# A change to a kernel

A Trainium2 kernel in Tile. Each change is traced through the code before it is run; then its result is given, and at the end why.

## The inputs

From the reference program:

~~~python
D_MODEL = 1024
BATCH = 1
SEQ = 512
DEPTH = 2
CTX_LEN = 256
GRID_W = 64
EPS = 1e-6
N_MOD = 6
N_HEADS = 8
N_KV_HEADS = 2
GQA_GROUP = N_HEADS // N_KV_HEADS
HEAD_DIM = 64
WINDOW = 128
ATTN_BLOCK = 128
ATTN_W = N_HEADS * HEAD_DIM
KV_W = N_KV_HEADS * HEAD_DIM
ROPE_BASE = 10000.0
ROPE_FREQS = HEAD_DIM // 4
POOL_SIZES = (2, 4, 8, 16)
POOL_GROUP_W = 64
POOL_W = len(POOL_SIZES) * POOL_GROUP_W
SGU_CHUNK = 128
SGU_GROUPS = 4
SGU_W = 256
SGU_GROUP_W = SGU_W // SGU_GROUPS
N_BRANCH = 3
Q_OFF = 0
K_OFF = Q_OFF + ATTN_W
V_OFF = K_OFF + KV_W
POOL_OFF = V_OFF + KV_W
SGU_U_OFF = POOL_OFF + POOL_W
SGU_V_OFF = SGU_U_OFF + SGU_W
GATE_OFF = SGU_V_OFF + SGU_W
IN_W = GATE_OFF + N_BRANCH * D_MODEL
PEER_HEADS = 8
PEER_KEYS = 128
PEER_EXPERTS = PEER_KEYS * PEER_KEYS
PEER_KEY_DIM = 256
PEER_HALF = PEER_KEY_DIM // 2
PEER_TOPK = 16
PEER_BLOCK = 128
kernel_name = "hybrid_dit_window_attn_pool_sgu_peer"
_drawn_inputs = setup_inputs
def setup_inputs(seed: int = 0) -> dict:
    key = jax.random.key(seed)
    ks = jax.random.split(key, 24)
    nrm = jax.random.normal
    f32 = jnp.float32
    L, D = DEPTH, D_MODEL
    return {
        "x": nrm(ks[0], (BATCH, SEQ, D), f32),
        "c": nrm(ks[1], (BATCH, D), f32),
        "ctx": nrm(ks[2], (BATCH, CTX_LEN, D), f32),
        "c_ctx": nrm(ks[3], (D,), f32),
        "w_mod": nrm(ks[4], (L, D, N_MOD * D), f32) * (0.5 * D ** -0.5),
        "b_mod": 0.02 * nrm(ks[5], (L, N_MOD * D), f32),
        "g_mix": 1.0 + 0.02 * nrm(ks[6], (L, D), f32),
        "g_ffn": 1.0 + 0.02 * nrm(ks[7], (L, D), f32),
        "w_in": nrm(ks[8], (L, D, IN_W), f32) * D ** -0.5,
        "attn_sink": 0.5 * nrm(ks[9], (L, N_HEADS), f32),
        "pool_w": nrm(ks[10], (L, len(POOL_SIZES), POOL_GROUP_W, POOL_GROUP_W), f32) * POOL_GROUP_W ** -0.5,
        "pool_scale": 1.0 + 0.02 * nrm(ks[11], (L, POOL_W), f32),
        "sgu_w": nrm(ks[12], (L, SGU_GROUPS, SGU_CHUNK, SGU_CHUNK), f32) * SGU_CHUNK ** -0.5,
        "sgu_b": 1.0 + 0.02 * nrm(ks[13], (L, SGU_GROUPS, SGU_CHUNK), f32),
        "w_br_attn": nrm(ks[14], (L, ATTN_W, D), f32) * ATTN_W ** -0.5,
        "w_br_pool": nrm(ks[15], (L, POOL_W, D), f32) * POOL_W ** -0.5,
        "w_br_sgu": nrm(ks[16], (L, SGU_W, D), f32) * SGU_W ** -0.5,
        "w_out": nrm(ks[17], (L, D, D), f32) * D ** -0.5,
        "peer_wq": nrm(ks[18], (L, D, PEER_HEADS * PEER_KEY_DIM), f32) * D ** -0.5,
        "peer_subkeys": nrm(ks[19], (L, PEER_HEADS, 2, PEER_KEYS, PEER_HALF), f32) * PEER_HALF ** -0.5,
        "peer_u": nrm(ks[20], (L, PEER_EXPERTS, D), f32) * D ** -0.5,
        "peer_v": 0.5 * nrm(ks[21], (L, PEER_EXPERTS, D), f32),
        "g_final": 1.0 + 0.02 * nrm(ks[22], (D,), f32),
    }
def setup_inputs(seed=0):
    import zlib
    import numpy as np
    out = dict(_drawn_inputs(seed))
    spreads = {}
    factors = {'g_mix': 4.432,
     'g_ffn': 25.352,
     'attn_sink': 8.0,
     'pool_scale': 5.971,
     'sgu_b': 19.228,
     'g_final': 8.028}
    for name, (base, spread) in spreads.items():
        noise = np.random.default_rng([zlib.crc32(name.encode()), seed]).standard_normal(out[name].shape)
        drawn = base * np.exp(spread * noise) if base else spread * noise
        out[name] = jnp.asarray(drawn.astype(out[name].dtype))
    for name, factor in factors.items():
        out[name] = (out[name] * factor).astype(out[name].dtype)
    return out
~~~

## The kernel

This version passes the check below. Parts that the changes do not touch are left out, as marked.

~~~python
from contextlib import ExitStack
import numpy as np
import concourse.bass as bass
import concourse.tile as tile
from concourse import mybir
from concourse._compat import with_exitstack
F32 = mybir.dt.float32
F32R = mybir.dt.float32r
F16 = mybir.dt.float16
I32 = mybir.dt.int32
U32 = mybir.dt.uint32
AF = mybir.ActivationFunctionType
ALU = mybir.AluOpType
AX = mybir.AxisListType
PSUM = bass.MemoryType.PSUM
DRAM = bass.MemoryType.DRAM
P = 128
D = 1024
NCH = D // P
SEQ = 512
CTX = 256
DEPTH = 2
EPS = 1e-6
NEG = -1e30
FLOW = -3.0e38
NM = 48
NEXP = P * P
SHUF = [(i + 16) % 32 for i in range(32)]
SLOTS = 128
NCAND = 136
GT = 32
GI = 4
GATHERED = (0, 128)
BRANCHES = ((2, "wbrS", 2), (1, "wbrP", 2), (0, "wbrA", 4))
RESIDENT = (40, 48)
RAW = ((3, 3), (3, 3))
class Background:
    def __init__(self):
        self.jobs = []
        self.busy = False
        self.in_order = True
    def add(self, gen, rate):
        job = [gen, rate, 0.0]
        self.jobs.append(job)
        return job
    def step(self, job):
        self.busy = True
        if next(job[0], self) is self:
            self.jobs.remove(job)
        self.busy = False
    def tick(self):
        if self.busy:
            return
        for job in list(self.jobs):
            job[2] += job[1]
            while job[2] >= 1.0 and job in self.jobs:
                job[2] -= 1.0
                self.step(job)
    def drain(self, job):
        while job in self.jobs:
            self.step(job)
@with_exitstack
def tile_backbone(ctx: ExitStack, tc: tile.TileContext, A, out, dbg=None):
    nc = tc.nc
    pe, dve, act, pool, sp = nc.tensor, nc.vector, nc.scalar, nc.gpsimd, nc.sync
    cp = ctx.enter_context(tc.tile_pool(name="const", bufs=1))
    dr = ctx.enter_context(tc.tile_pool(name="scratch", bufs=1, space=DRAM))
    bg = Background()
    A["vf"] = A["v"].rearrange("l i j d -> (l i j) d")
    def const(name, shape, dt, src):
        t = cp.tile(shape, dt, name=name)
        sp.dma_start(t, src)
        return t
    ident = const("ident", [P, P], F32, A["k_ident"])
    identR = cp.tile([P, P], F32R, name="identR")
    dve.tensor_copy(identR, ident)
    mask = cp.tile([P, 384], F32R, name="mask")
    with tc.tile_pool(name="tmp", bufs=1) as tmp:
        mask32 = tmp.tile([P, 384], F32, name="mask32")
        sp.dma_start(mask32, A["k_mask"])
        dve.tensor_copy(mask, mask32)
    io2 = cp.tile([P, P, 2], F16, name="io2")
    pool.iota(io2, pattern=[[1, P], [0, 2]], base=0, channel_multiplier=0, allow_small_or_imprecise_dtypes=True)
    io8 = cp.tile([P, 16, 8], F16, name="io8")
    pool.iota(io8, pattern=[[1, 16], [0, 8]], base=0, channel_multiplier=0, allow_small_or_imprecise_dtypes=True)
    ones = cp.tile([P, 1], F32, name="ones")
    dve.memset(ones, 1.0)
    onesR = cp.tile([P, P], F32R, name="onesR")
    dve.tensor_copy(onesR, ones.to_broadcast([P, P]))
    xT = cp.tile([P, NCH, SEQ], F32, name="xT")
    kcz = cp.tile([P, 2, 2, CTX], F32R, name="kcz")
    dve.memset(kcz.rearrange("p a b t -> p (a b t)").bitcast(F32), 0.0)
    vc = cp.tile([P, 2, P], F32, name="vc")
    gains = const("gains", [P, 5, NCH], F32, A["gains"])
    mod = [cp.tile([P, 2, NM], F32, name=f"mod{l}") for l in range(DEPTH)]
    bm = const("bm", [P, DEPTH, NM], F32, A["bmod"])
    cD = dr.tile([P, NCH, CTX], F32, name="cD")
    ctx_right = ExitStack()
    def load_silu(pl):
        silu = pl.tile([P, 2, D], F32, name="silu", tag="silu", bufs=1)
        sp.dma_start(silu, bass.AP(tensor=A["cond"].tensor, offset=A["cond"].offset, ap=[[0, P], [1, 2 * D]]))
        act.activation(silu, silu, AF.Silu)
        return silu
    cols_in_order = [False]
    def mod_cols(pl, tag, bufs, silu, l, o, conds):
        w = pl.tile([P, D], F32, name="wm", tag=tag, bufs=bufs)
        sp.dma_start(w, A["wmodT"][l, o])
        for cd in conds:
            j = w if cd == conds[-1] else pl.tile([P, D], F32, name="mj", tag="mj", bufs=1)
            ins = dve.tensor_tensor_reduce(out=j, in0=w, in1=silu[:, cd], op0=ALU.mult, op1=ALU.add, scale=1.0,
                                           scalar=bm[:, l, o:o + 1], accum_out=mod[l][:, cd, o:o + 1])
            if l > 0 and bg.busy and cols_in_order[0]:
                tc.keep_in_program_order(ins)
            yield
    def mod_finish(l, cd, part):
        m = mod[l][:, cd]
        if part == 1:
            dve.scalar_tensor_tensor(m[:, 8:16], m[:, 8:16], 1.0, gains[:, l], op0=ALU.add, op1=ALU.mult)
        else:
            dve.tensor_scalar(m[:, 16:24], m[:, 16:24], 0.5, None, op0=ALU.mult)
            dve.scalar_tensor_tensor(m[:, 32:40], m[:, 32:40], 1.0, gains[:, 2 + l], op0=ALU.add, op1=ALU.mult)
    def mods_pe(pl, ps, l, conds):
        for g in range(4):
            o = 8 + 2 * g
            w = pl.tile([P, NCH, 256], F32, name="wmn", tag="wmn", bufs=2)
            sp.dma_start(w, A["wmodN"][g])
            p = ps.tile([P, 256], F32, name="pmod", tag="mm")
            for c in range(NCH):
                pe.matmul(p[:2], conds[:, c], w[:, c], start=c == 0, stop=c == NCH - 1)
            r = pl.tile([2, 256], F32, name="rmod", tag="rmod", bufs=2)
            act.copy(r, p[:2])
            t = ps.tile([P, 2, 2], F32, name="tmod", tag="po", bufs=1)
            for k in range(2):
                pe.transpose(t[:, k], r[:, k * P:(k + 1) * P], ident[:2, :2])
            dve.tensor_tensor(mod[l][:, :, o:o + 2], t.rearrange("p k c -> p c k"),
                              bm[:, l:l + 1, o:o + 2].to_broadcast([P, 2, 2]), op=ALU.add)
            yield
    def mods(pl, tag, bufs, silu, l, cols, conds):
        for o in cols:
            yield from mod_cols(pl, tag, bufs, silu, l, o, conds)
        for cd in conds:
            mod_finish(l, cd, 1 if cols[0] < 16 else 2)
    turn = [0.0, 0.5]
    rawp = [None, 0, 0]
    def raw_pool(es, bufs, parts=2):
        rawp[:] = [es.enter_context(tc.tile_pool(name="wr", bufs=1)), bufs, parts]
    def sub_engine():
        turn[0] += turn[1]
        if turn[0] >= 1.0:
            turn[0] -= 1.0
            return dve
        return pool
    def load_split(src, n, own):
        raw = rawp[0].tile([P, n], F32, name="wraw", tag="wraw", bufs=rawp[1])
        sp.dma_start(raw, src)
        hp_, bufs = (own, 1) if own else (rawp[0], rawp[2])
        hi = hp_.tile([P, n], F32R, name="whi", tag="whi", bufs=bufs)
        lo = hp_.tile([P, n], F32R, name="wlo", tag="wlo", bufs=bufs)
        act.copy(hi, raw)
        sub_engine().tensor_tensor(lo, raw, hi.bitcast(F32), op=ALU.subtract)
        return hi, lo
    class Weights:
        def __init__(self, srcs, ahead=1, own=None):
            self.srcs = list(srcs)
            self.own = own
            self.ahead = ahead
            self.ready = [load_split(*self.srcs.pop(0), own) for _ in range(ahead)]
        def take(self):
            while self.srcs and len(self.ready) <= self.ahead:
                self.ready.append(load_split(*self.srcs.pop(0), self.own))
            got = self.ready.pop(0)
            bg.tick()
            return got
    def split(hi, lo, src):
        act.copy(hi, src)
        dve.tensor_tensor(lo, src, hi.bitcast(F32), op=ALU.subtract)
    def mm3(ps, wh, wl, xh, xl):
        n = len(wh)
        for i in range(n):
            pe.matmul(ps, wh[i], xh[i], start=i == 0, stop=False)
            pe.matmul(ps, wh[i], xl[i], start=False, stop=False)
        for i in range(n):
            pe.matmul(ps, wl[i], xh[i], start=False, stop=i == n - 1)
    def chunks(t, n=NCH, w=P):
        return [t[:, i * w:(i + 1) * w] for i in range(n)]
    def rsqrt(r, v, wk, n):
        y = wk.tile([P, n], F32, name="nr", tag="nr", bufs=2)
        t = wk.tile([P, n], F32, name="nt", tag="nt", bufs=2)
        dve.tensor_scalar(t.bitcast(I32), v.bitcast(I32), 1, None, op0=ALU.arith_shift_right)
        dve.tensor_scalar(y.bitcast(I32), t.bitcast(I32), -1.0, float(0x5F3759DF), op0=ALU.mult, op1=ALU.add)
        for i in range(3):
            dve.scalar_tensor_tensor(t, y, -0.5, y, op0=ALU.mult, op1=ALU.mult)
            dve.tensor_tensor(t, t, v, op=ALU.mult)
            dve.scalar_tensor_tensor(r if i == 2 else y, t, 1.5, y, op0=ALU.add, op1=ALU.mult)
    class Norm:
        def __init__(self, name, T, v, wk, tags, bufs):
            self.nb = T // P
            self.T, self.v, self.wk, self.tags, self.bufs = T, v[:, :self.nb], wk, tags, bufs
            self.r = cp.tile([P, self.nb], F32, name=f"rms{name}")
            self.n = 0
            self.sums = []
        def add(self, x):
            i = self.n % 4
            q = self.wk.tile([P, self.T], F32, name="nsq", tag=self.tags[i > 0], bufs=self.bufs[i > 0])
            act.activation(q, x, AF.Square)
            if i == 0:
                self.sums.append(q)
            elif self.n < NCH - 1:
                (dve if self.n > 3 else pool).tensor_tensor(self.sums[-1], self.sums[-1], q, op=ALU.add)
            else:
                self.sums.append(q)
            self.n += 1
            if self.n == NCH - 1:
                dve.tensor_tensor(self.sums[1], self.sums[1], self.sums[0], op=ALU.add)
            if self.n == NCH:
                for i in (1, 2):
                    for b in range(self.nb):
                        pe.matmul(self.v[:, b:b + 1], self.sums[i][:, b * P:(b + 1) * P], ones, start=i == 1 and b == 0,
                                  stop=i == 2 and b == self.nb - 1)
                dve.tensor_scalar(self.r, self.v, 1.0 / D, EPS, op0=ALU.mult, op1=ALU.add)
                rsqrt(self.r, self.r, self.wk, self.nb)
    def norm(name, x, T, wk, ps, tags, bufs):
        n = Norm(name, T, ps.tile([P, 512], F32, name="nv", tag="mm"), wk, tags, bufs)
        for c in x:
            n.add(c)
        return n.r
    def rstd_bc(r, T, wk, ps, nt):
        nb = T // P
        rh = wk.tile([P, nb], F32R, name="nrh", tag="nrh", bufs=1)
        rl = wk.tile([P, nb], F32, name="nrl", tag="nrl", bufs=1)
        dve.tensor_copy(rh, r)
        dve.tensor_tensor(rl, r, rh.bitcast(F32), op=ALU.subtract)
        dh, dl = (wk.tile([P, nb, P], F32R, name="ndg", tag="at", bufs=nt) for _ in range(2))
# ... lines 234 to 236 left out
        bc = ps.tile([P, T], F32, name="nbc", tag="mm")
        pe.matmul(bc, onesR, dh.rearrange("p b t -> p (b t)"), start=True, stop=False)
        pe.matmul(bc, onesR, dl.rearrange("p b t -> p (b t)"), start=False, stop=True)
        return bc
    def modulate(x, T, r, m, base, hp, wk, ps, nt, into=None):
        bc = rstd_bc(r, T, wk, ps, nt)
        h = None
        if into is None:
            h = hp.tile([P, 2, NCH, T], F32R, name="h", tag="h", bufs=1)
            into = parts(h)
        for c in range(NCH):
            t = wk.tile([P, T], F32, name="nx", tag="at", bufs=nt)
            dve.scalar_tensor_tensor(t, x[c], m[:, base + 8 + c:base + 9 + c], bc, op0=ALU.mult, op1=ALU.mult)
            sh = m[:, base + c:base + c + 1]
            if c % 4 == 1:
                act.activation(t, t, AF.Identity, bias=sh)
                act.copy(into[0][c], t)
                pool.tensor_tensor(into[1][c], t, into[0][c].bitcast(F32), op=ALU.subtract)
            else:
                act.activation(into[0][c], t, AF.Identity, bias=sh)
                dve.scalar_tensor_tensor(into[1][c], t, sh, into[0][c].bitcast(F32), op0=ALU.add, op1=ALU.subtract)
        return h
    def parts(h):
        return [h[:, 0, c] for c in range(NCH)], [h[:, 1, c] for c in range(NCH)]
    def proj(ps, ws, hh, hl, T):
        wh, wl = ws.take()
        p = ps.tile([P, T], F32, name="pj", tag="mm")
        mm3(p, chunks(wh), chunks(wl), hh, hl)
        return p
    def zero_padded(kz, src):
        for k in range(2):
            r = slice(64 * k, 64 * k + 64)
            split(kz[r, k, 0], kz[r, k, 1], src[r])
    def values(ps, l, hh, hl, nb, vN, gv):
        nv = P if gv is None else 384
        pt = []
        for _ in range(nb // 2):
            pc = ps.tile([P, 1024], F32, name="pvv", tag="pc", bufs=2)
            pt += [pc[:, :nv], pc[:, 512:512 + nv]]
        for c2 in range(NCH // 2):
            cc = slice(2 * c2, 2 * c2 + 2)
            raw = rawp[0].tile([P, 2, nv], F32, name="wvr", tag="wraw", bufs=rawp[1])
            sp.dma_start(raw, A["wvs"][l][:, cc, :nv])
            wh = rawp[0].tile([P, 2, nv], F32R, name="wvh", tag="whi", bufs=rawp[2])
            wl = rawp[0].tile([P, 2, nv], F32R, name="wvl", tag="wlo", bufs=rawp[2])
            split(wh, wl, raw)
            for k in range(2):
                c = 2 * c2 + k
                for b in range(nb):
                    s = slice(b * P, (b + 1) * P)
                    pe.matmul(pt[b], hh[c][:, s], wh[:, k], start=c == 0, stop=False)
                    pe.matmul(pt[b], hl[c][:, s], wh[:, k], start=False, stop=False)
                    pe.matmul(pt[b], hh[c][:, s], wl[:, k], start=False, stop=c == NCH - 1)
        for b in range(nb):
            act.copy(vN[:, b], pt[b][:, :P])
            if gv is not None:
                act.activation(gv[:, b], pt[b][:, P:], AF.Gelu_apprx_tanh)
    def ctx_keys_values(l, x, pl, ps, nt):
        h = pl.tile([P, 2, NCH, CTX], F32R, name="hc", tag="mg", bufs=1)
        hh, hl = parts(h)
        modulate(x, CTX, norm("c1", x, CTX, pl, ps, ("rs", "tt"), (2, 3)), mod[l][:, 1], 0, None, pl, ps, nt, into=(hh, hl))
        kc = pl.tile([P, CTX], F32, name="kc", tag="rs", bufs=2)
        act.copy(kc, proj(ps, Weights([(A["winT"][l, 0], D)]), hh, hl, CTX))
        zero_padded(kcz, kc)
        values(ps, l, hh, hl, 2, vc, None)
    def mixer(l, x, r, lat, ps, start=None, clear=None, after_attention=None, finish=None):
        T = SEQ if lat else CTX
        nb = T // P
        m = mod[l][:, 0 if lat else 1]
        with ExitStack() as es:
            raw_pool(es, 3, 2 if lat else 3)
            pl = es.enter_context(tc.tile_pool(name="mx", bufs=1))
            NAT = 4
            h = modulate([x[:, c] for c in range(NCH)], T, r, m, 0, pl, pl, ps, NAT)
            hh, hl = parts(h)
            if start is not None:
                start(pl, ps)
            def wbr(br, wn, nk):
                return [s_ for o in range(NCH) for s_ in ((A["winT"][l, 9 + br * NCH + o], D), (A[wn][l, o], nk * P))]
# ... lines 316 to 319 left out
            vN = pl.tile([P, nb, P], F32, name="vN") if lat else vc
            uv = pl.tile([P, 2, 2 * T], F32, name="uv", tag="yF")
            u = uv[:, 0].rearrange("p (i t) -> p i t", i=2)
            gv = uv[:, 1].rearrange("p (b c) -> p b c", b=nb)
            values(ps, l, hh, hl, nb, vN, gv)
            for i in range(2):
                act.activation(u[:, i], proj(ps, ws, hh, hl, T), AF.Gelu_apprx_tanh)
            vs = pl.tile([P, nb], F32, name="vs")
            for b in range(nb):
                j = pl.tile([P, 256], F32, name="vj", tag="rs", bufs=2)
# ... lines 330 to 335 left out
            sw = pl.tile([P, 4, P], F32, name="sw")
            sp.dma_start(sw, A["sguT"][l])
            sb = pl.tile([P, 2, P], F32, name="sb")
# ... lines 339 to 342 left out
            pw = pl.tile([P, 2, P], F32, name="pw")
# ... lines 344 to 346 left out
                    sp.dma_start(pw[64 * k:64 * k + 64, i, 64 * k:64 * k + 64], A["poolw"][l, 2 * i + k])
            psc = pl.tile([P, 2], F32, name="psc")
            sp.dma_start(psc, A["pscale"][l])
            yp = pl.tile([P, 2, 2, T], F32R, name="yp", tag="yp")
            W = T + 16
            means = []
            for i in range(2):
                z = pl.tile([P, W], F32, name="z", tag="at", bufs=NAT)
                pool.memset(z[:, :8], 0.0)
                pool.memset(z[:, 8 + T:], 0.0)
                act.copy(z[:, 8:8 + T], proj(ps, ws, hh, hl, T))
                inv = pl.tile([P, T], F32, name="inv", tag="tt", bufs=3)
                sp.dma_start(inv, A["k_invl" if lat else "k_invc"][:, i])
                prev, s = z, 1
                for lev in range(2 * i + 2):
                    nxt = pl.tile([P, W], F32, name="zw", tag="at", bufs=NAT)
# ... lines 363 to 375 left out
                d = pl.tile([P, T], F32, name="pd", tag="rs", bufs=2)
                means.append(d)
                pool.tensor_tensor(d, prev[:, 8:8 + T], inv, op=ALU.mult)
                pool.tensor_tensor(d, d, z[:, 8:8 + T], op=ALU.subtract)
            ys = pl.tile([P, 2, 2, T], F32R, name="ys", tag="ys")
            for i in range(2):
                p = ps.tile([P, nb, P], F32, name="pm", tag="mm")
                for b in range(nb):
                    for k in range(2):
                        g = 2 * i + k
                        pe.matmul(p[64 * k:64 * k + 64, b], gv[:, b, 64 * g:64 * g + 64], sw[:, g], start=True, stop=True)
                t = pl.tile([P, T], F32, name="yt", tag="tt", bufs=3)
                dve.tensor_tensor(t.rearrange("p (b q) -> p b q", b=nb), p, sb[:, i:i + 1].to_broadcast([P, nb, P]), op=ALU.add)
                dve.tensor_tensor(t, t, u[:, i], op=ALU.mult)
                split(ys[:, 0, i], ys[:, 1, i], t)
            mg = pl.tile([P, NCH, T], F32, name="mg", tag="mg", bufs=1)
            mr = []
            def branch(br, wn, nk):
                if br == 0:
                    yh = pl.tile([P, 4, T], F32R, name="yh", tag="yp")
                    yl = pl.tile([P, 4, T], F32R, name="yl", tag="ys")
                    for k in range(4):
                        split(yh[:, k], yl[:, k], yF[:, k])
                    y = [yh[:, k] for k in range(4)], [yl[:, k] for k in range(4)]
                else:
                    yy = yp if br == 1 else ys
                    y = [yy[:, 0, k] for k in range(2)], [yy[:, 1, k] for k in range(2)]
                for o in range(NCH):
                    pg = proj(ps, ws, hh, hl, T)
                    th = pl.tile([P, T], F32, name="th", tag="tt", bufs=3)
                    act.activation(th, pg, AF.Tanh, scale=0.5)
                    wh, wl = ws.take()
                    pb = ps.tile([P, T], F32, name="pb", tag="mm")
                    mm3(pb, chunks(wh, nk), chunks(wl, nk), *y)
                    if br == 2:
                        dve.scalar_tensor_tensor(mg[:, o], th, 1.0, pb, op0=ALU.add, op1=ALU.mult)
                    else:
                        t = pl.tile([P, T], F32, name="mt", tag="tt", bufs=3)
                        dve.scalar_tensor_tensor(t, th, 1.0, pb, op0=ALU.add, op1=ALU.mult)
                        (pool if br == 1 or o < 6 else dve).tensor_tensor(mg[:, o], mg[:, o], t, op=ALU.add)
                        if br == 0:
                            split(mr[0][o], mr[1][o], mg[:, o])
                    yield
            def whole(steps):
                for _ in steps:
                    pass
            whole(branch(*BRANCHES[0]))
            for i in range(2):
                p = ps.tile([P, T], F32, name="pp", tag="mm")
                pe.matmul(p, pw[:, i], means[i], start=True, stop=True)
                t = pl.tile([P, T], F32, name="pt", tag="tt", bufs=3)
                act.mul(t, p, psc[:, i:i + 1])
                split(yp[:, 0, i], yp[:, 1, i], t)
            second = branch(*BRANCHES[1])
            if clear is not None:
                clear()
            ea = ExitStack()
            at = ea.enter_context(tc.tile_pool(name="att", bufs=1))
            if lat:
                cos = at.tile([P, T], F32, name="cos")
                sp.dma_start(cos, A["k_cos"])
                sin = at.tile([P, T], F32, name="sin")
                sp.dma_start(sin, A["k_sin"])
            def rope(t):
                s = pl.tile([P, T], F32, name="rs", tag="rs", bufs=2)
                dve.stream_shuffle(s, t, SHUF)
                pool.tensor_tensor(s, s, sin, op=ALU.mult)
                dve.tensor_tensor(t, t, cos, op=ALU.mult)
                dve.tensor_tensor(t, t, s, op=ALU.add)
            kT = at.tile([P, T], F32, name="kT", tag="qT", bufs=2)
            act.copy(kT, proj(ps, ws, hh, hl, T))
            if lat:
                rope(kT)
                kz = at.tile([P, 2, 2, T], F32R, name="kz")
# ... lines 450 to 453 left out
            sk = at.tile([P, 8], F32, name="sk")
            sp.dma_start(sk, bass.AP(tensor=A["sink"].tensor, offset=A["sink"].offset + l * 8, ap=[[0, P], [1, 8]]))
            nsk = at.tile([P, 8], F32, name="nsk")
            dve.tensor_scalar(nsk, sk, -1.0, None, op0=ALU.mult)
            yF = pl.tile([P, 4, T], F32, name="yF", tag="yF")
            def scores(qs2, g, b):
                qs = slice(b * P, (b + 1) * P)
                b0, b1 = (max(b - 1, 0), min(b + 2, nb)) if lat else (0, 0)
                nw = (b1 - b0) * P
                mo = (b0 - b + 1) * P
                segs = [(vN, j, (j - b0) * P) for j in range(b0, b1)] + [(vc, j, nw + j * P) for j in range(2)]
                pr = []
                for kv in range(2):
                    hd = 4 * kv + g
                    s = pl.tile([P, nw + CTX], F32, name="s", tag="at", bufs=NAT)
                    st = at.tile([P, 4], F32, name="st", tag="st", bufs=6)
                    pc = ps.tile([P, 1024], F32, name="pc", tag="pc", bufs=2)
                    def dots(o, kz_, last):
                        pe.matmul(o, qs2[:, 0, qs], kz_[:, 0], start=True, stop=False)
                        pe.matmul(o, qs2[:, 0, qs], kz_[:, 1], start=False, stop=False)
                        pe.matmul(o, qs2[:, 1, qs], kz_[:, 0], start=False, stop=last)
                    if lat:
                        pw_ = pc[:, 512 - nw:512]
                        dots(pw_, kz[:, kv, :, b0 * P:b1 * P], False)
                        pe.matmul(pw_, identR, mask[:, mo:mo + nw], start=False, stop=True)
                    dots(pc[:, 512:512 + CTX], kcz[:, kv], True)
                    sc = pc[:, 512 - nw:512 + CTX]
                    dve.tensor_reduce(st[:, 0:1], sc, axis=AX.X, op=ALU.max, negate=True)
                    dve.tensor_tensor(st[:, 0:1], st[:, 0:1], nsk[:, hd:hd + 1], op=ALU.min)
                    act.activation(s, sc, AF.Exp, bias=st[:, 0:1], accum_out=st[:, 1:2])
# ... lines 484 to 486 left out
                    dg = at.tile([P, P], F32, name="dg", tag="dg", bufs=4)
                    dve.tensor_scalar(dg, ident, st[:, 1:2], None, op0=ALU.mult)
                    pr.append((s, dg))
                return pr, segs, qs
            def weigh(po, pr, segs, qs):
                for n0 in range(0, len(segs), 2):
                    sg = segs[n0:n0 + 2]
                    pt = ps.tile([P, 2, 2, P], F32, name="ptp", tag="mm")
                    for n, (_, _, off) in enumerate(sg):
                        for kv in range(2):
                            s, dg = pr[kv]
                            pe.matmul(pt[:, n, kv], s[:, off:off + P], dg, start=True, stop=True)
                    sT = pl.tile([P, 2, 2, P], F32, name="sT", tag="rs", bufs=2)
                    act.copy(sT[:, :len(sg)], pt[:, :len(sg)])
                    for n, (vv, j, _) in enumerate(sg):
                        for kv in range(2):
                            r = slice(64 * kv, 64 * kv + 64)
                            pe.matmul(po[r, qs], vv[:, j, r], sT[:, n, kv], start=n0 + n == 0, stop=n0 + n == len(segs) - 1)
            def finish_block():
                if last:
                    po, g, *rest = last.pop()
                    weigh(po, *rest)
                    if rest[2].stop == T:
                        act.copy(yF[:, g], po)
            last = []
            for g in range(4):
                q = at.tile([P, T], F32, name="qT", tag="qT", bufs=2)
                act.mul(q, proj(ps, ws, hh, hl, T), 0.125)
                if lat:
                    rope(q)
                qs2 = at.tile([P, 2, T], F32R, name="qs2", tag="qs2", bufs=2)
                split(qs2[:, 0], qs2[:, 1], q)
                finish_block()
                po = ps.tile([P, T], F32, name="po", tag="po", bufs=1)
                for b in range(nb):
# ... lines 522 to 524 left out
                    finish_block()
                    last.append((po, g, *found))
            finish_block()
            whole(second)
            if after_attention is not None:
                after_attention(pl, ps)
            ea.close()
            mp = es.enter_context(tc.tile_pool(name="mr", bufs=1))
            for n in range(2):
                mr.append([mp.tile([P, T], F32R, name=f"mr{n}{o}") for o in range(NCH - 1)]
                          + [pl.tile([P, T], F32R, name="mr", tag="at", bufs=NAT)])
            whole(branch(*BRANCHES[2]))
            mh, ml = mr
            nr = Norm(f"f{l}{int(lat)}", T, ps.tile([P, T], F32, name="nv", tag="po", bufs=1), pl, ("rs", "tt"), (2, 3))
            for o in range(NCH):
                wh, wl = ws.take()
                p = ps.tile([P, T], F32, name="pw_", tag="mm")
# ... lines 542 to 547 left out
    def retrieval(pk, ps, l, h, T, R, sc, nsc, own=None):
        nb = T // P
        hh, hl = parts(h)
        R += [dict(sf=pk.tile([P, 2, 16, 8], F16, name=f"sf{b}"), ts=pk.tile([P, 16, 8], F32, name=f"ts{b}"),
                  tp=pk.tile([P, 16, 8], U32, name=f"tp{b}"), si=pk.tile([P, 2, 16, 8], U32, name=f"si{b}")) for b in range(nb)]
        ws = Weights([(A["wq"][l, n], D) for n in range(16)], 0, own)
        for hd in range(8):
            sbk = pk.tile([P, 2, P], F32, name="sbk", tag="sbk", bufs=2)
            sp.dma_start(sbk, A["subk"][l][:, 2 * hd:2 * hd + 2])
            sv = [pk.tile([P, 2, 16], F32, name="sv", tag=f"sv{b}", bufs=2) for b in range(nb)]
            for p_ in range(2):
                wh, wl = ws.take()
                pq = ps.tile([P, T], F32, name="pq", tag="mm")
                mm3(pq, chunks(wh), chunks(wl), hh, hl)
                q = pk.tile([P, T], F32, name="q", tag="q", bufs=2)
                act.copy(q, pq)
                s = ps.tile([P, nb, P], F32, name="sc", tag=sc, bufs=nsc)
                for b in range(nb):
                    pe.matmul(s[:, b], q[:, b * P:(b + 1) * P], sbk[:, p_], start=True, stop=True)
                for b in range(nb):
                    s2 = pk.tile([P, P], F32, name="s2", tag="s2", bufs=2)
                    si = R[b]["si"][:, p_, :, hd]
                    v = sv[b][:, p_]
                    dve.max(v[:, 0:8], s[:, b])
                    dve.max_index(si[:, 0:8], v[:, 0:8], s[:, b])
                    dve.match_replace(s2, in_to_replace=v[:, 0:8], in_values=s[:, b], imm_value=FLOW)
                    dve.max(v[:, 8:16], s2)
                    dve.max_index(si[:, 8:16], v[:, 8:16], s2)
                if p_ == 0:
                    yield
            for b in range(nb):
                cand = pk.tile([P, NCAND], F32, name="cand", tag="cand", bufs=2)
                v1, v2 = sv[b][:, 0], sv[b][:, 1]
                dve.tensor_tensor(cand[:, :P].rearrange("p (a b) -> p a b", a=8),
                                  v1[:, 0:8].unsqueeze(2).to_broadcast([P, 8, 16]),
                                  v2[:, None, :].to_broadcast([P, 8, 16]), op=ALU.add)
                dve.tensor_scalar(cand[:, P:], v1[:, 8:16], v2[:, 0:1], None, op0=ALU.add)
                c2 = pk.tile([P, NCAND], F32, name="c2", tag="c2", bufs=2)
                ts, tp = R[b]["ts"][:, :, hd], R[b]["tp"][:, :, hd]
                dve.max(ts[:, 0:8], cand)
                dve.max_index(tp[:, 0:8], ts[:, 0:8], cand)
                dve.match_replace(c2, in_to_replace=ts[:, 0:8], in_values=cand, imm_value=FLOW)
                dve.max(ts[:, 8:16], c2)
                dve.max_index(tp[:, 8:16], ts[:, 8:16], c2)
            yield
    def experts(pk, r, nk=16):
        def sm(name, dt=F32, bufs=1):
            return pk.tile([P, SLOTS], dt, name=name, tag=name, bufs=bufs)
# ... lines 596 to 608 left out
        for n, (pos, nm) in enumerate(((a_, "ri"), (b_, "rj"))):
            t = sm(nm)
            for k0 in range(0, 16, nk):
                ks = slice(k0, k0 + nk)
                oh = pk.tile([P, nk, 16, 8], F16, name="loh", tag="loh", bufs=1)
# ... lines 614 to 624 left out
        z = pk.tile([P, 8], F32, name="zz", tag="zz", bufs=2)
# ... lines 626 to 629 left out
    gp = ctx.enter_context(tc.tile_pool(name="gat", bufs=1))
    g4 = [None]
    NG4 = 4
    def gather_prepare(pk, ps, l, r, h, t0, n, slot, nk=16):
        ri, rj, e = experts(pk, r, nk)
        b = dict(n=n, t0=t0, hN=gp.tile([P, D], F32, name="hN", tag=f"hN{slot}"),
                 idx=gp.tile([P, SLOTS], I32, name="idx", tag=f"idx{slot}"),
                 gate=gp.tile([P, SLOTS], F32, name="gate", tag=f"gate{slot}"), dots=gp.tile([P, SLOTS], F32, name="dots", tag="dots"))
        f = pk.tile([P, SLOTS], F32, name="f", tag="hf", bufs=1)
        dve.tensor_scalar(f, ri, float(P), float(l * NEXP), op0=ALU.mult, op1=ALU.add)
        dve.tensor_tensor(b["idx"], f, rj, op=ALU.add)
        dve.tensor_copy(b["gate"], e)
        for half in range(2):
            pt = ps.tile([P, 4, P], F32, name="ph", tag="mm")
            for k in range(4):
                c = 4 * half + k
                pe.matmul(pt[:, k], h[:, 0, c, t0:t0 + P], identR, start=True, stop=False)
                pe.matmul(pt[:, k], h[:, 1, c, t0:t0 + P], identR, start=False, stop=True)
            act.copy(b["hN"][:, half * 512:half * 512 + 512], pt.rearrange("p k d -> p (k d)"))
        return (ri, rj, e), b
    def gather(blocks):
        def rows(table, b, s):
            g = g4[0].tile([P, D], F32, name="g4", tag="g4", bufs=NG4)[:b["n"]]
            pool.indirect_dma_start(out=g, out_offset=None, in_=A[table],
                                    in_offset=bass.IndirectOffsetOnAxis(ap=b["idx"][:b["n"], s:s + 1], axis=0))
            return g
# ... lines 656 to 678 left out
    def gather_add(ps, tag, x, b, m):
        n, t0 = b["n"], b["t0"]
        for half in range(2):
            pt = ps.tile([P, 4, P], F32, name="ga", tag=tag)
            for k in range(4):
                pe.transpose(pt[:, k, :n], b["hN"][:n, (4 * half + k) * P:(4 * half + k + 1) * P], ident[:n, :n])
            for k in range(4):
                c = 4 * half + k
                xs = x[c][:, t0:t0 + n]
                dve.scalar_tensor_tensor(xs, pt[:, k, :n], m[:, 40 + c:41 + c], xs, op0=ALU.mult, op1=ALU.add)
    def peer(l, r, rates):
        n_g = GATHERED[l]
        T = SEQ - n_g
        x, m = xT, mod[l][:, 0]
        gd = dr.tile([T // GT, P // GI, P, GI, GT], F32, name=f"gd{l}")
        ad = dr.tile([P, P, T], F32, name=f"ad{l}")
# ... lines 695 to 697 left out
        def pace(r):
            for job in bg.jobs:
                job[1] = r
# ... lines 701 to 706 left out
        with ExitStack() as es:
            pl = es.enter_context(tc.tile_pool(name="px", bufs=1))
            ps = es.enter_context(tc.tile_pool(name="pps", bufs=3, space=PSUM))
            with tc.tile_pool(name="pn", bufs=1) as pn:
                h = modulate([x[:, c] for c in range(NCH)], SEQ, r, m, 24, pl, pn, ps, 4)
            hh, hl = ([a[:, n_g:] for a in hs] for hs in parts(h))
            cols = pl.tile([P, 4, SEQ], F16, name="cols")
            def activations(*tiles):
# ... lines 715 to 717 left out
                pas = [ps.tile([P, T], F32, name="pa", tag="mm") for _ in tiles]
# ... lines 719 to 728 left out
            with tc.tile_pool(name="pk", bufs=1) as pk, tc.tile_pool(name="pu", bufs=1) as pu:
                def gates(b, res):
                    pt = ps.tile([P, 3, P], F32, name="ptr", tag="sc", bufs=3)
# ... lines 732 to 735 left out
                    gf = pk.tile([P, P], F32, name="gf", tag="lf", bufs=1)
# ... lines 737 to 740 left out
                    for t0 in range(max(b * P, n_g), (b + 1) * P, 8):
                        td = t0 - n_g
                        if td % GT == 0:
                            gs = pu.tile([P, P, GT], F32, name="gs", tag="gs", bufs=2)
                        def oh(nm):
                            return pu.tile([P, 4, P, 2], F16, name=nm, tag=nm, bufs=2)
                        def col(n):
                            return cols[:, n, t0:t0 + 8].rearrange("p (a b) -> p a b", b=2)[:, :, None, :].to_broadcast([P, 4, P, 2])
# ... lines 749 to 754 left out
                        for q in range(2):
                            pg = ps.tile([P, 4, P], F32, name="pg", tag="pg", bufs=2)
                            for k in range(4):
                                a_, b_ = divmod(4 * q + k, 2)
                                pe.matmul(pg[:, k], oj[:, a_, :, b_], oi[:, a_, :, b_], start=True, stop=False)
                                pe.matmul(pg[:, k], ol[:, a_, :, b_], oi[:, a_, :, b_], start=False, stop=True)
                            o = (td + 4 * q) % GT
                            act.mul(gs[:, :, o:o + 4], pg.rearrange("p t i -> p i t"), 1.0 / 1024)
                        if (td + 8) % GT == 0:
                            act.dma_start(gd[td // GT].rearrange("g p i t -> p g i t"), gs.rearrange("p (g i) t -> p g i t", i=GI))
                        yield
                def front():
                    R = []
                    yield from retrieval(pk, ps, l, h, SEQ, R, "sc", 3)
                    for b in range(SEQ // P):
                        n = min(n_g - b * P, P)
                        if n > 0:
                            res, blk = gather_prepare(pk, ps, l, R[b], h, b * P, n, b)
                            blocks.append(blk)
                            own.append(bg.add(gather([blk]), rates[1]))
                        else:
                            res = experts(pk, R[b])
                        if n < P:
                            yield from gates(b, res)
                steps = 16 + (T + P - 1) // P + T // 8
                fj = bg.add(front(), steps / (spilled - 2))
                for i in range(1, spilled):
                    new = [pu.tile([P, T], F32, name="a", tag="a", bufs=2) for _ in range(2 if i == 1 else 1)]
# ... lines 783 to 785 left out
                    if i == 40:
                        pace_ = [j for j in bg.jobs if j is not fj]
                        for j in pace_:
                            j[1] = rates[1]
                bg.drain(fj)
            ar = ctx_right.enter_context(tc.tile_pool(name=f"ar{l}", bufs=1, side="right"))
            ws.ahead = 2
            pace(rates[2])
            for i in range(spilled, P):
                kept[i] = ar.tile([P, T], F32, name=f"a{i}")
                activations(kept[i])
        with tc.tile_pool(name="vx", bufs=2) as vx, tc.tile_pool(name="vps", bufs=1, space=PSUM) as ps:
            pace(rates[3])
            full = [ps.tile([P, SEQ], F32, name=f"acc{c}") for c in range(NCH)]
            acc = [a[:, n_g:] for a in full]
            g = [None]
            def weighted(n):
                i = order[n]
                if n % GI == 0:
                    g[0] = vx.tile([P, T // GT, GI, GT], F32, name="g", tag="g")
# ... lines 806 to 808 left out
                else:
                    a = vx.tile([P, T], F32, name="a2", tag="a2", bufs=3)
                    sp.dma_start(a, ad[i])
                w = vx.tile([P, T], F32, name="w", tag="w")
                dve.tensor_tensor(w.rearrange("p (t s) -> p t s", s=GT), a.rearrange("p (t s) -> p t s", s=GT),
                                  g[0][:, :, i % GI], op=ALU.mult)
                ah = vx.tile([P, T], F32R, name="ah", tag="ah", bufs=3)
                al = vx.tile([P, T], F32R, name="al", tag="al", bufs=3)
# ... lines 817 to 819 left out
            for n in range(P):
# ... lines 821 to 824 left out
                for c in range(NCH):
                    s = slice(c * P, (c + 1) * P)
                    pe.matmul(acc[c], wh[:, s], ah, start=n == 0, stop=False)
                    pe.matmul(acc[c], wh[:, s], al, start=False, stop=False)
                    pe.matmul(acc[c], wl[:, s], ah, start=False, stop=n == P - 1 and not blocks)
            for job in own:
                bg.drain(job)
            for c in range(NCH):
                for b in blocks:
                    pe.matmul(full[c][:, b["t0"]:b["t0"] + b["n"]], b["hN"][:b["n"], c * P:(c + 1) * P], ident[:b["n"], :b["n"]],
                              start=False, stop=True)
                dve.scalar_tensor_tensor(x[:, c], full[c], m[:, 40 + c:41 + c], x[:, c], op0=ALU.mult, op1=ALU.add)
                if c == 0:
                    nr = Norm(f"m{l}", SEQ, full[0], vx, ("w", "a2"), (2, 3))
                nr.add(x[:, c])
        er.close()
        ctx_right.close()
        return nr.r
    cblocks = []
    right = ExitStack()
    hp = right.enter_context(tc.tile_pool(name="hc", bufs=1, side="right"))
    cx = ExitStack()
    cxp = cx.enter_context(tc.tile_pool(name="cx", bufs=1, side="right"))
    cT = cxp.tile([P, NCH, CTX], F32, name="cT")
    sp.dma_start(cT, A["ctxT"])
    eh = ExitStack()
    mps = eh.enter_context(tc.tile_pool(name="mps", bufs=3, space=PSUM))
    with tc.tile_pool(name="m0", bufs=1) as m0:
        conds = m0.tile([P, NCH, 2], F32, name="conds")
# ... lines 854 to 856 left out
        with tc.tile_pool(name="m1", bufs=1, side="right") as m1:
            for half, _ in zip(range(4), mods_pe(m1, mps, 0, conds)):
                for o in (2 * half, 2 * half + 1):
                    for _ in mod_cols(m0, "wm", 3, silu, 0, o, (1, 0)):
                        pass
        for cd in (1, 0):
            mod_finish(0, cd, 1)
        sp.dma_start(xT, A["xT"])
        turn[1] = 0.2
        rx = []
        mj = []
        def rest_of_mods(pl, ps):
            mj.append(bg.add(mods(m0, "wm", 3, silu, 0, range(16, NM), (1, 0)), 1.0))
        def second_layer(pl, ps):
            rx.append(norm("x0", [xT[:, c] for c in range(NCH)], SEQ, m0, ps, ("nsum", "nsq"), (2, 2)))
            bg.drain(mj.pop())
            mj.append(bg.add(mods(m0, "wm", 3, silu, 1, range(16), (1, 0)), 1.5))
        def rest(pl, ps, nt):
            for job in mj:
                bg.drain(job)
        rc = norm("c0", [cT[:, c] for c in range(NCH)], CTX, m0, mps, ("nsum", "nsq"), (2, 2))
        rc = mixer(0, cT, rc, False, mps, start=rest_of_mods, after_attention=second_layer, finish=rest)
    sp.dma_start(cD, cT)
    hc = []
    def context_experts(pk, ps):
        R = []
        yield from retrieval(pk, ps, 0, hc[0], CTX, R, "po", 1, pk)
        for b in range(2):
            cblocks.append(gather_prepare(pk, ps, 0, R[b], hc[0], b * P, P, b, 8)[1])
            yield
    jobs = []
    def find_experts(pl, ps):
        hc.append(modulate([cT[:, c] for c in range(NCH)], CTX, rc, mod[0][:, 1], 24, hp, pl, ps, 4))
        cx.close()
        pk = right.enter_context(tc.tile_pool(name="pkc", bufs=1, side="right"))
        jobs.append(bg.add(context_experts(pk, ps), 1.5))
    def gather_experts():
        bg.drain(jobs.pop())
        right.close()
        g4[0] = ctx.enter_context(tc.tile_pool(name="g4", bufs=1, side="right"))
        jobs.append(bg.add(gather(cblocks), 1.8))
    def dump(k):
        if dbg is not None:
            sp.dma_start(dbg[f"x{k}"], xT)
    turn[1] = 0.4
    def faster(pl, ps):
        jobs[0][1] = 2.6
    r = mixer(0, xT, rx[0], True, mps, start=find_experts, clear=gather_experts, after_attention=faster)
    eh.close()
    dump(1)
    with tc.manual_schedule(engines={mybir.EngineType.Pool}):
        r = peer(0, r, (2.0, 1.6, 2.2, 1.6))
    dump(2)
    def second_context(pl, ps):
        bg.drain(jobs.pop())
        c1 = pl.tile([P, NCH, CTX], F32, name="c1", tag="yp")
        sp.dma_start(c1, cD)
        xs = [c1[:, c] for c in range(NCH)]
        for b in range(2):
            gather_add(ps, "mm", xs, cblocks[b], mod[0][:, 1])
        ctx_keys_values(1, xs, pl, ps, 4)
        cols_in_order[0] = True
        silu = gp.tile([P, 1, D], F32, name="silu", tag="hN1")
        sp.dma_start(silu, bass.AP(tensor=A["cond"].tensor, offset=A["cond"].offset, ap=[[0, P], [1, D]]))
        act.activation(silu, silu, AF.Silu)
        jobs.append(bg.add(mods(g4[0], "g4", NG4, silu, 1, range(16, NM), (0,)), 1.5))
    def all_mods(pl, ps):
        bg.drain(jobs.pop())
    jobs[0][1] = 3.5
    with tc.tile_pool(name="mps", bufs=3, space=PSUM) as mps:
        r = mixer(1, xT, r, True, mps, start=second_context, after_attention=all_mods)
    dump(3)
    with tc.manual_schedule(engines={mybir.EngineType.Pool}):
        r = peer(1, r, (0, 1.2, 1.2, 1.0))
    dump(4)
    with tc.tile_pool(name="fin", bufs=1) as pf, tc.tile_pool(name="fps", bufs=1, space=PSUM) as ps:
        bc = rstd_bc(r, SEQ, pf, ps, 4)
        for c in range(NCH):
            o = pf.tile([P, SEQ], F32, name="o", tag="o", bufs=NCH)
            dve.scalar_tensor_tensor(o, xT[:, c], gains[:, 4, c:c + 1], bc, op0=ALU.mult, op1=ALU.mult)
            sp.dma_start(out[:, c], o)
def _layout(inputs):
    def a(n):
        return np.asarray(inputs[n])
    def cols(v):
        return v.reshape(-1, P).T
    def tiles(w):
        k, o = w.shape
        return w.reshape(k // P, P, o // P, P).transpose(2, 1, 0, 3).reshape(o // P, P, k)
    L = DEPTH
# ... lines 947 to 950 left out
    r = {
        "xT": a("x")[0].T.reshape(NCH, P, SEQ).transpose(1, 0, 2),
        "ctxT": a("ctx")[0].T.reshape(NCH, P, CTX).transpose(1, 0, 2),
        "cond": np.concatenate([a("c")[0], a("c_ctx")]),
        "condT": np.stack([a("c")[0], a("c_ctx")]).reshape(2, NCH, P).transpose(2, 1, 0),
# ... lines 956 to 981 left out
    r["k_cos"] = np.tile(np.stack([cos, cos], 2).reshape(SEQ, 64).T, (2, 1))
    r["k_sin"] = np.tile(np.stack([-sin, sin], 2).reshape(SEQ, 64).T, (2, 1))
    qi, kj = np.arange(P)[:, None], np.arange(384)[None, :]
    r["k_mask"] = np.where(np.abs(kj - 128 - qi) <= 128, 0.0, NEG).astype(f)
    r["k_ident"] = np.eye(P, dtype=f)
    for n, T in (("k_invl", SEQ), ("k_invc", CTX)):
        t = np.arange(T)
        rows = [1.0 / (np.clip(t + s // 2, 0, T) - np.clip(t - s // 2, 0, T)) for s in (2, 4, 8, 16)]
        r[n] = np.repeat(np.stack(rows), 64, 0).reshape(2, P, T).transpose(1, 0, 2).astype(f)
    return {k: np.ascontiguousarray(v) for k, v in r.items()}
def kernel(**inputs):
    import concourse.bacc as _bacc
    from concourse.bass_utils import run_bass_kernel_spmd as _run
    arrays = {f"in_{k}_dram": v for k, v in _layout(inputs).items()}
    nc = _bacc.Bacc("TRN2", target_bir_lowering=False, num_devices=1)
    aps = {k[3:-5]: nc.dram_tensor(k, v.shape, mybir.dt.from_np(v.dtype), kind="ExternalInput").ap() for k, v in arrays.items()}
    out = nc.dram_tensor("out_0_dram", (P, NCH, SEQ), F32, kind="ExternalOutput").ap()
    with tile.TileContext(nc) as tc:
        tile_backbone(tc, aps, out)
    r = _run(nc, [arrays], core_ids=[0])
    o = np.asarray(r.results[0]["out_0_dram"])
    return np.ascontiguousarray(o.transpose(1, 0, 2).reshape(D, SEQ).T)[None]
~~~

## The check

Each version is built for the chip and then run in the instruction-level simulator with its race detector on. The run must end, and the outputs must be finite and agree with the reference within bounds. A version can fail by a data race, a semaphore race, a deadlock, NaN or inf, wrong values, a read of memory that it has not written, or a refusal by the build. The simulator fills memory that was never written with NaN and refuses most reads of bytes that still belong to an earlier tile. Tile gives a tile its slot at its first write; tiles of one tag take their slots in the order in which the code first writes them, while other ready work may be reordered; a deadlock over slots is found when the kernel is built. The race detector takes semaphore waits and drains, with what follows from them, as order. Queue order serves between TensorE's matmuls and transposes, except in the row-tile case below; on another engine it does not order a compute instruction's write after an earlier compute instruction's read, whatever the distance. It also counts as data races, when nothing orders them, two engines on one PSUM bank and 32-partition quadrant, reads included; two matmuls from different row tiles of one tiling mode into one bank and quadrant; and two Pool instructions in which different Q7 cores both read or both write the same 16 partitions, the cores being counted from each operand's start partition. A wait on an engine's compute instruction covers its earlier compute instructions. Most reads of SBUF or PSUM bytes last written under another tensor's name are refused, padding included.

## Change 1, to the kernel above

~~~diff
--- before.py
+++ after.py
@@ -164,12 +164,16 @@
             self.srcs = list(srcs)
             self.own = own
             self.ahead = ahead
+            self.first = True
             self.ready = [load_split(*self.srcs.pop(0), own) for _ in range(ahead)]
         def take(self):
+            if self.first:
+                bg.tick()
             while self.srcs and len(self.ready) <= self.ahead:
                 self.ready.append(load_split(*self.srcs.pop(0), self.own))
             got = self.ready.pop(0)
-            bg.tick()
+            if not self.first:
+                bg.tick()
             return got
     def split(hi, lo, src):
         act.copy(hi, src)
@@ -291,15 +295,19 @@
             act.copy(vN[:, b], pt[b][:, :P])
             if gv is not None:
                 act.activation(gv[:, b], pt[b][:, P:], AF.Gelu_apprx_tanh)
-    def ctx_keys_values(l, x, pl, ps, nt):
-        h = pl.tile([P, 2, NCH, CTX], F32R, name="hc", tag="mg", bufs=1)
+    def ctx_keys_values(l, x, pk, ps):
+        h = pk.tile([P, 2, NCH, CTX], F32R, name="hc")
         hh, hl = parts(h)
-        modulate(x, CTX, norm("c1", x, CTX, pl, ps, ("rs", "tt"), (2, 3)), mod[l][:, 1], 0, None, pl, ps, nt, into=(hh, hl))
-        kc = pl.tile([P, CTX], F32, name="kc", tag="rs", bufs=2)
+        r = norm("c1", x, CTX, pk, ps, ("nsum", "nsq"), (2, 2))
+        yield
+        modulate(x, CTX, r, mod[l][:, 1], 0, None, pk, ps, 3, into=(hh, hl))
+        yield
+        kc = pk.tile([P, CTX], F32, name="kc")
         act.copy(kc, proj(ps, Weights([(A["winT"][l, 0], D)]), hh, hl, CTX))
         zero_padded(kcz, kc)
+        yield
         values(ps, l, hh, hl, 2, vc, None)
-    def mixer(l, x, r, lat, ps, start=None, clear=None, after_attention=None, finish=None):
+    def mixer(l, x, r, lat, ps, start=None, settle=None, clear=None, after_attention=None, finish=None):
         T = SEQ if lat else CTX
         nb = T // P
         m = mod[l][:, 0 if lat else 1]
@@ -347,7 +355,6 @@
                     sp.dma_start(pw[64 * k:64 * k + 64, i, 64 * k:64 * k + 64], A["poolw"][l, 2 * i + k])
             psc = pl.tile([P, 2], F32, name="psc")
             sp.dma_start(psc, A["pscale"][l])
-            yp = pl.tile([P, 2, 2, T], F32R, name="yp", tag="yp")
             W = T + 16
             means = []
             for i in range(2):
@@ -420,6 +427,9 @@
                 for _ in steps:
                     pass
             whole(branch(*BRANCHES[0]))
+            if settle is not None:
+                settle()
+            yp = pl.tile([P, 2, 2, T], F32R, name="yp", tag="yp")
             for i in range(2):
                 p = ps.tile([P, T], F32, name="pp", tag="mm")
                 pe.matmul(p, pw[:, i], means[i], start=True, stop=True)
@@ -877,19 +887,19 @@
         rc = norm("c0", [cT[:, c] for c in range(NCH)], CTX, m0, mps, ("nsum", "nsq"), (2, 2))
         rc = mixer(0, cT, rc, False, mps, start=rest_of_mods, after_attention=second_layer, finish=rest)
     sp.dma_start(cD, cT)
-    hc = []
-    def context_experts(pk, ps):
+    def context_experts(ps):
+        h = modulate([cT[:, c] for c in range(NCH)], CTX, rc, mod[0][:, 1], 24, hp, cxp, ps, 3)
+        cx.close()
+        yield
+        pk = right.enter_context(tc.tile_pool(name="pkc", bufs=1, side="right"))
         R = []
-        yield from retrieval(pk, ps, 0, hc[0], CTX, R, "po", 1, pk)
+        yield from retrieval(pk, ps, 0, h, CTX, R, "po", 1, pk)
         for b in range(2):
-            cblocks.append(gather_prepare(pk, ps, 0, R[b], hc[0], b * P, P, b, 8)[1])
+            cblocks.append(gather_prepare(pk, ps, 0, R[b], h, b * P, P, b, 8)[1])
             yield
     jobs = []
     def find_experts(pl, ps):
-        hc.append(modulate([cT[:, c] for c in range(NCH)], CTX, rc, mod[0][:, 1], 24, hp, pl, ps, 4))
-        cx.close()
-        pk = right.enter_context(tc.tile_pool(name="pkc", bufs=1, side="right"))
-        jobs.append(bg.add(context_experts(pk, ps), 1.5))
+        jobs.append(bg.add(context_experts(ps), 1.5))
     def gather_experts():
         bg.drain(jobs.pop())
         right.close()
@@ -907,14 +917,22 @@
     with tc.manual_schedule(engines={mybir.EngineType.Pool}):
         r = peer(0, r, (2.0, 1.6, 2.2, 1.6))
     dump(2)
-    def second_context(pl, ps):
-        bg.drain(jobs.pop())
+    kv = ExitStack()
+    def context_after(pl, pk, ps):
         c1 = pl.tile([P, NCH, CTX], F32, name="c1", tag="yp")
         sp.dma_start(c1, cD)
         xs = [c1[:, c] for c in range(NCH)]
         for b in range(2):
             gather_add(ps, "mm", xs, cblocks[b], mod[0][:, 1])
-        ctx_keys_values(1, xs, pl, ps, 4)
+            yield
+        yield from ctx_keys_values(1, xs, pk, ps)
+    def second_context(pl, ps):
+        bg.drain(jobs.pop())
+        pk = kv.enter_context(tc.tile_pool(name="kvc", bufs=1))
+        jobs.append(bg.add(context_after(pl, pk, ps), 1.0))
+    def context_done():
+        bg.drain(jobs.pop())
+        kv.close()
         cols_in_order[0] = True
         silu = gp.tile([P, 1, D], F32, name="silu", tag="hN1")
         sp.dma_start(silu, bass.AP(tensor=A["cond"].tensor, offset=A["cond"].offset, ap=[[0, P], [1, D]]))
@@ -924,7 +942,7 @@
         bg.drain(jobs.pop())
     jobs[0][1] = 3.5
     with tc.tile_pool(name="mps", bufs=3, space=PSUM) as mps:
-        r = mixer(1, xT, r, True, mps, start=second_context, after_attention=all_mods)
+        r = mixer(1, xT, r, True, mps, start=second_context, settle=context_done, after_attention=all_mods)
     dump(3)
     with tc.manual_schedule(engines={mybir.EngineType.Pool}):
         r = peer(1, r, (0, 1.2, 1.2, 1.0))
~~~

### Trace

**Step 1. The hunks.**
- `Weights`: adds `self.first = True`. The tick goes before the load when `first`, and after the pop otherwise. Touches the ordering around tags `wraw`, `whi`, `wlo`.
- `ctx_keys_values`: becomes a generator with its own pool `pk`, tags `hc`, `nsum`, `nsq`, `at` (3), `kc`.
- `mixer`: new `settle` hook after the first branch. `yp` is now created after it.
- `context_experts`: does `modulate` itself from `cxp` with `nt` 3, closes `cx`, yields, then opens `pkc`.
- `second_context`: queues `context_after` at rate 1.0 with pool `kvc`. `context_done` drains it, closes the pool, and starts the modulation columns.

**Step 2. Is `first` ever cleared?** No printed line sets it to False. `if not self.first` therefore never fires, and every take ticks exactly once, before its loads. The total number of ticks is unchanged. A take inside a job still returns from `tick` through `if self.busy`. The flag is dead code, and each tick is simply earlier.

**Step 3. Can a background load starve on `whi`/`wlo`?** The latent mixer calls `raw_pool(es, 3, 2 if lat else 3)`, so each part tag has two slots. The line that creates `ws` is left out. `Weights` has the default `ahead=1`, so `ahead` is likely 1 here.
- Trip at a take: `ready` holds one pair (slot A) and the tick runs next.
- The job's `load_split` takes slot B, its `proj` consumes it, and B is free again.
- In `values`, the four `c2` trips each take one pair, each released by its 6 matmuls (2 chunks x 2 blocks give 12 with both values of `k`). B serves all four while A stays held.
- Afterwards the foreground loads its next pair into B and pops A.

With the tick after the pop, A and B would both have been held. Moving it early closes this, since slots come from those that are free.

**Step 4. When do the steps of `context_after` run?** Rate 1.0 gives one per take:
- u0: `gather_add` block 0
- u1: block 1
- z0: norm
- z1: modulate
- branch gate o=0: `kc` and `kcz`
- branch weight o=0: `values`

Sixteen takes belong to the first branch, so the job ends early, and `context_done` drains it in any case.

**Step 5. PSUM.** The job uses `mm` (3 slots) for `ga`, `nv`, `nbc`, `pj`, and `pc` (2) for one `pvv`. At each tick, does the foreground hold an `mm` tile whose reader comes later? In `proj`, `take` precedes `ps.tile`. In `branch`, `th` reads `pg` before the second take, and `pb` is created after it. The foreground `values` has no take, and both its `pc` tiles are copied out before the first tick. `nbc` lives across eight reads within one step. No accumulation group of the mixer is split by a tick.

**Step 6. SBUF tags of `mx`.** `means` holds both `rs` slots from the z loop until the `pp` matmuls, after `settle`. The old code took `rs` and `tt` for `kc` and the norm. The new code takes `kc`, `nsum`, `nsq` from `pk`, so no job step asks for `rs`. `c1` has tag `yp` with one slot of 8 x 256 x 4 = 8 KiB. Its last readers are in the modulate step. `yp` (2 x 2 x 512 x 4 = 8 KiB) is created after the drain, so first writes come in the order c1, yp, yh. Had `yp` stayed ahead of the hook, its readers would have followed c1's first write; that hazard is absent.

**Step 7. Is `yp` unbound in the first branch?** `BRANCHES[0]` has `br` 2, and `yp if br == 1 else ys` evaluates only `ys`. The generator for `br` 1 runs later. The outer name `kv` is shadowed by the loops in `scores` and `weigh`, which are their own locals.

**Step 8. Norm and modulate with small tags.** Eight squares: n=0 and n=4 take `nsum` (2). The others take `nsq` (2): n=1,2,3,5,6 are each added and released, and n=7 is kept. In `at` (3): `dh`, `dl`, then `nx`. `dh` and `dl` are released by the two `nbc` matmuls, and the second `nx` follows. Program order is always feasible.

**Step 9. Pools and space.** `kvc` opens above `wr` and `mx` and closes before `att` opens, so the stack order holds. Its size is hc 16384 + nsum 2048 + nsq 2048 + at 3072 + kc 1024 = 24576 bytes plus small tiles. The later `mr` pool in the same place has 14 x 2048 = 28672 bytes above the same pools, with `g4` at the same size. The peak does not rise. Pools that gain tiles after a later pool opens already occur (`wr` under `mx`). `cxp` grows by about 3 KiB, but in the latent mixer `pkc` replaces it, and its `whi`, `wlo`, `q`, `sbk` alone come to 12 KiB. In the context phase T is 256 and the mixer tiles are half size.

**Step 10. Right side and `cT`.** `cx.close()` follows the modulate reads of `cT`. `pkc` opens one step later, above `hc`, and `right.close()` comes only after the drain. `rc` and columns 24 to 39 of `mod[0][:, 1]` were finished by the context mixer's `finish` hook. `po` with one slot is used by retrieval only until `clear`; attention takes it afterwards.

**Step 11. `kcz`, `vc`, `silu`, columns.** The job writes `kcz` and `vc` before `settle` ends, and layer 1's `scores` read them later. Layer 0's reads are earlier, and tracked dependencies order the overwrite. `silu` takes tag `hN1` after the drain, so the block 1 transposes precede it. `g4` is free because the gather job was drained in `second_context`. The 32 columns now start later; `all_mods` drains the rest before the output gate and column 24 onward are needed. The in-order DVE instructions wait on earlier loads and readers and on the `silu` activation.

**Step 12. Does the earlier tick hurt `peer`?** Parts there are 3 (`RAW`). At a tick the foreground holds one pair and retrieval takes one. With `ahead` 2 it holds two, and the front job is already drained. Pool stays in program order: a gather now precedes the next `lo` subtract and needs its `idx` and earlier readers of `g4`. Parts of `activations`, `weighted` and `gather` are left out, so this rests on the printed lines.

**Step 13. Weighing.** No fault was found. The riskiest new access is the job's `whi`/`wlo` load beside a held foreground pair in two slots. It is closed by the `bg.tick()` placed before the loading loop. Next is `c1` in tag `yp`, closed by creating `yp` after `settle()`. The remaining doubt is slot order in the builder and the hidden lines. The forecast is a pass.

Verdict before the run: it passes the check (chance of passing: 84 in 100).

### Result

The version passed the check.

## Why change 1 passed

A near version deadlocked:

~~~text
DeadlockException: Deadlock detected!
Tile wm_23779 (needed by I-23780, InstDMACopy from kernel.py::107) is waiting for a slot of tag 'g4' of pool 'g4' (bufs=4); all of that tag's slots are held by wm_23644, wm_23696, wm_23699, wm_23743.
Tile whi_23134 (needed by I-23136, InstTensorCopy from kernel.py::159) is waiting for a slot of tag 'whi' (without tag= or offset=, a tile's tag is its name) of pool 'wr' (bufs=2); all of that tag's slots are held by whi_22997, whi_23127.
Tile wvr_23220 (needed by I-23221, InstDMACopy from kernel.py::279) is waiting for a slot of tag 'wraw' of pool 'wr' (bufs=3); all of that tag's slots are held by wraw_23132, wraw_23195, wvr_23202.
[cut]
~~~

From that version to this one:

~~~diff
--- before.py
+++ after.py
@@ -165,10 +165,14 @@
             self.own = own
             self.ahead = ahead
+            self.first = True
             self.ready = [load_split(*self.srcs.pop(0), own) for _ in range(ahead)]
         def take(self):
+            if self.first:
+                bg.tick()
             while self.srcs and len(self.ready) <= self.ahead:
                 self.ready.append(load_split(*self.srcs.pop(0), self.own))
             got = self.ready.pop(0)
-            bg.tick()
+            if not self.first:
+                bg.tick()
             return got
     def split(hi, lo, src):
~~~

The riskiest change is that layer 1's context keys and values now run as a background job that loads from `wr`, where the latent mixer has two `whi` and two `wlo` slots. `if self.first: bg.tick()` stands before the loading loop, and nothing clears `first`. At each tick the foreground therefore holds only its ready pair, and the job can load, multiply and release the other slot.

The near version ticked after `got = self.ready.pop(0)`, with one pair popped but unread and one ready. Its message fits: `whi_22997` and `whi_23127` hold both slots while `whi_23134` waits at a tensor copy, likely the job's load for `kc`. The pair popped is released only by foreground matmuls. Their `mm` tile is first written after the job's `pj`, which needs the waiting pair. The `wvr_23220` and `wm_23779` waits are likely downstream.

The rule comes from the check's text (slots at first write, one tag in code order) and the message. The starting kernel also ticked after the pop. It was protected because `ctx_keys_values` ran whole inside `start`, and `context_experts` passed its own pool `pk` for the parts.

On a chip. No chip run of this version is shown, and a pass in the simulator leaves that open.

The trace in hindsight. The forecast was right, and step 3 decided it by the real cause. Some steps contain errors.
- Step 3, "each released by its 6 matmuls": each `c2` trip has 3 matmuls x 2 blocks x 2 values of `k` = 12.
- Step 6, "Had `yp` stayed ahead of the hook, its readers would have followed c1's first write": the slot goes at first write, and the first `split(yp...)` already followed the hook. Step 13 repeats this with "closed by creating `yp` after `settle()`".

- Step 10, columns 24 to 39 of `mod[0][:, 1]` "were finished by the context mixer's `finish` hook": `second_layer`, the `after_attention` hook, finishes them with `bg.drain(mj.pop())`. The `finish` hook `rest` drains layer 1's first 16 columns, and `rc` is what the mixer returns.

Step 3 infers `ahead` from a left-out line, and step 12 relies on partly hidden peer code. The pass settles the doubts over slot order and space for this build.

To carry over. When work that loads weights is moved into a background job, count at each tick the foreground's ready pairs plus any popped but unread, against the slots of the tag both share.
